# A change to a kernel

A Trainium2 kernel in Tile. Each change is traced through the code before it is run; then its result is given, and at the end why.

## The inputs

From the reference program:

~~~python
D_MODEL = 1024
BATCH = 1
SEQ = 2048
DEPTH = 1
MLA_HEADS = 8
MLA_Q_RANK = 256
MLA_KV_RANK = 128
MLA_NOPE_DIM = 64
MLA_ROPE_DIM = 32
MLA_QK_DIM = MLA_NOPE_DIM + MLA_ROPE_DIM
MLA_V_DIM = 64
MLA_WIDTH = MLA_HEADS * MLA_V_DIM
DSA_HEADS = 8
DSA_KV_HEADS = 2
DSA_HEAD_DIM = 64
DSA_WIDTH = DSA_HEADS * DSA_HEAD_DIM
DSA_ROT_DIM = DSA_HEAD_DIM // 4
IDX_HEADS = 8
IDX_DIM = 32
IDX_ROT_DIM = IDX_DIM // 4
INDEX_TOPK_MAX = 256
ROPE_THETA = 500000.0
Q_BLOCK = 128
NORM_EPS = 1e-6
IN_SPLITS = (
    MLA_Q_RANK, MLA_KV_RANK, MLA_ROPE_DIM, MLA_WIDTH,
    DSA_HEADS * DSA_HEAD_DIM, DSA_KV_HEADS * DSA_HEAD_DIM,
    DSA_KV_HEADS * DSA_HEAD_DIM, DSA_WIDTH,
    IDX_HEADS * IDX_DIM, IDX_DIM, IDX_HEADS,
    D_MODEL, D_MODEL,
)
D_IN = sum(IN_SPLITS)
kernel_name = 'hybrid_mla_dsa_gated_block'
_drawn_inputs = setup_inputs
def setup_inputs(seed: int = 0) -> dict:
    key = jax.random.key(seed)
    ks = jax.random.split(key, 20)
    f32 = jnp.float32
    def w(k, shape, fan_in):
        return jax.random.normal(k, shape, f32) * fan_in ** -0.5
    def g(k, n):
        return 1.0 + 0.01 * jax.random.normal(k, (DEPTH, n), f32)
    x = jax.random.normal(ks[0], (BATCH, SEQ, D_MODEL), f32)
    positions = jnp.broadcast_to(jnp.arange(SEQ, dtype=jnp.int32)[None, :], (BATCH, SEQ))
    return {
        'x': x,
        'positions': positions,
        'norm_gain': g(ks[1], D_MODEL),
        'w_in': w(ks[2], (DEPTH, D_MODEL, D_IN), D_MODEL),
        'b_merge': 0.01 * jax.random.normal(ks[3], (DEPTH, 2, D_MODEL), f32),
        'mla_q_norm': g(ks[4], MLA_Q_RANK),
        'mla_w_uq': w(ks[5], (DEPTH, MLA_Q_RANK, MLA_HEADS * MLA_QK_DIM), MLA_Q_RANK),
        'mla_kv_norm': g(ks[6], MLA_KV_RANK),
        'mla_w_ukv': w(ks[7], (DEPTH, MLA_KV_RANK, MLA_HEADS * (MLA_NOPE_DIM + MLA_V_DIM)), MLA_KV_RANK),
        'mla_q_gain': g(ks[8], MLA_QK_DIM),
        'mla_k_gain': g(ks[9], MLA_QK_DIM),
        'dsa_q_gain': g(ks[10], DSA_HEAD_DIM),
        'dsa_k_gain': g(ks[11], DSA_HEAD_DIM),
        'w_branch_mla': w(ks[12], (DEPTH, MLA_WIDTH, D_MODEL), MLA_WIDTH),
        'w_branch_dsa': w(ks[13], (DEPTH, DSA_WIDTH, D_MODEL), DSA_WIDTH),
        'w_out': w(ks[14], (DEPTH, D_MODEL, D_MODEL), D_MODEL),
    }
def setup_inputs(seed=0):
    import zlib
    import numpy as np
    out = dict(_drawn_inputs(seed))
    spreads = {}
    factors = {'norm_gain': 8.0,
     'b_merge': 43.645,
     'mla_q_norm': 8.0,
     'mla_kv_norm': 8.0,
     'mla_q_gain': 8.0,
     'mla_k_gain': 8.0,
     'dsa_q_gain': 8.0,
     'dsa_k_gain': 8.0}
    for name, (base, spread) in spreads.items():
        noise = np.random.default_rng([zlib.crc32(name.encode()), seed]).standard_normal(out[name].shape)
        drawn = base * np.exp(spread * noise) if base else spread * noise
        out[name] = __import__('jax').numpy.asarray(drawn.astype(out[name].dtype))
    for name, factor in factors.items():
        out[name] = (out[name] * factor).astype(out[name].dtype)
    return out
~~~

## The kernel

This version passes the check below. Parts that the changes do not touch are left out, as marked.

~~~python
from contextlib import ExitStack
from statistics import NormalDist
import numpy as np
import concourse.bass as bass
import concourse.tile as tile
from concourse import mybir
F32 = mybir.dt.float32
F32R = mybir.dt.float32r
BF = mybir.dt.bfloat16
I32 = mybir.dt.int32
U8 = mybir.dt.uint8
AF = mybir.ActivationFunctionType
OP = mybir.AluOpType
AX = mybir.AxisListType.X
PSUM = bass.MemoryType.PSUM
DRAM = bass.MemoryType.DRAM
P = 128
S = 2048
D = 1024
NT = S // P
NG = S // 512
KC = D // P
H = 8
# ... lines 24 to 35 left out
N_GAIN = 1216
# ... lines 37 to 42 left out
class Block:
# ... lines 44 to 46 left out
    def pool(self, stack, name, space=None, side=None):
        kw = {}
        if space is not None:
            kw["space"] = space
        if side is not None:
            kw["side"] = side
        return stack.enter_context(self.tc.tile_pool(name=name, bufs=1, **kw))
    def rsqrt(self, pool, ssq, n, inv, tag, iters=3):
# ... lines 55 to 57 left out
        nc.vector.tensor_scalar(v, ssq, inv, NORM_EPS, op0=OP.mult, op1=OP.add)
        nc.vector.tensor_scalar(y.bitcast(I32), v.bitcast(I32), -0.5, 1597463007.0, op0=OP.mult, op1=OP.add)
        for _ in range(iters):
            nc.vector.scalar_tensor_tensor(t, y, -0.5, v, op0=OP.mult, op1=OP.mult)
            nc.vector.tensor_tensor(t, t, y, op=OP.mult)
            nc.vector.scalar_tensor_tensor(y, t, 1.5, y, op0=OP.add, op1=OP.mult)
        return y
    def rope(self, eng, pool, dst, src, t, heads, half, tag):
        st = 16 // half
        c = self.cos[:, t, ::st][:, None, None, :].to_broadcast([P, heads, 2, half])
        s = self.sin[:, t, ::st][:, None, None, :].to_broadcast([P, heads, 2, half])
        w = pool.tile([P, 2, heads, 2, half], F32, name="rp_" + tag, tag="rp_" + tag)
        x = src.rearrange("p h (a f) -> p h a f", a=2)
        o = dst.rearrange("p h (a f) -> p h a f", a=2)
        eng.tensor_tensor(w[:, 0], x, c, op=OP.mult)
        eng.tensor_tensor(w[:, 1], x, s, op=OP.mult)
        eng.tensor_tensor(o[:, :, 0], w[:, 0, :, 0], w[:, 1, :, 1], op=OP.subtract)
        eng.tensor_tensor(o[:, :, 1], w[:, 0, :, 1], w[:, 1, :, 0], op=OP.add)
    def split(self, eng, hi, lo, src, eng_lo=None):
        if eng is self.nc.scalar:
            eng.activation(hi, src, AF.Copy)
        else:
            eng.tensor_scalar(hi, src, 1.0, 0.0, op0=OP.mult, op1=OP.add)
        (eng_lo or eng).tensor_tensor(lo, src, hi.bitcast(F32), op=OP.subtract)
    def mm3(self, ps, lhi, llo, rhi, rlo, start=True, stop=True):
        mm = self.nc.tensor.matmul
        mm(ps, lhi, rhi, start=start, stop=False)
        mm(ps, lhi, rlo, start=False, stop=False)
        mm(ps, llo, rhi, start=False, stop=stop)
    def move(self, dst, src):
        self.nc.sync.dma_start(dst.bitcast(F32), src.bitcast(F32))
    def dram(self, shape, dtype, name):
        return self.dp.tile(shape, dtype, name=name, tag=name)
    def setup(self):
        nc, a = self.nc, self.a
        cp = self.pool(self.ctx, "consts")
        self.dp = self.pool(self.ctx, "spill", space=DRAM)
        self.cp = cp
        self.gains = cp.tile([P, N_GAIN], F32, name="gains")
        nc.sync.dma_start(self.gains, bcast(a["gains"], N_GAIN))
        self.bm = cp.tile([P, 16], F32, name="bm")
        nc.sync.dma_start(self.bm, a["b_merge"])
        self.guess = cp.tile([P, 2, NT], F32, name="guess")
        nc.sync.dma_start(self.guess, a["guess"])
        pos = cp.tile([P, NT], I32, name="pos")
        nc.sync.dma_start(pos, a["positions"])
        self.ident = cp.tile([P, P], F32, name="ident")
        self.identb = cp.tile([P, P], BF, name="identb")
        self.tri = cp.tile([P, P], F32, name="tri")
        self.trib = cp.tile([P, P], BF, name="trib")
        self.ones = cp.tile([P, 64], F32, name="ones")
        self.iota8 = cp.tile([P, 8], F32, name="iota8")
        self.bad = cp.tile([P, 1], F32, name="bad")
        self.sel = cp.tile([P, 1], F32, name="sel")
        nc.vector.memset(self.ones, 1.0)
        nc.vector.memset(self.bad, 0.0)
        nc.vector.memset(self.sel, SELECTED)
        d = cp.tile([P, P], I32, name="diff")
        nc.gpsimd.iota(d, pattern=[[1, P]], base=0, channel_multiplier=-1)
        nc.vector.tensor_scalar(self.ident, d, 0.0, None, op0=OP.is_equal)
        nc.vector.tensor_scalar(self.identb, d, 0.0, None, op0=OP.is_equal)
        nc.vector.tensor_scalar(self.tri, d, 0.0, NEG, op0=OP.is_gt, op1=OP.mult)
        nc.vector.tensor_scalar(self.trib, d, 0.0, NEG, op0=OP.is_gt, op1=OP.mult)
        i8 = cp.tile([P, 8], I32, name="i8")
        nc.gpsimd.iota(i8, pattern=[[1, 8]], base=0, channel_multiplier=0)
        nc.vector.tensor_copy(self.iota8, i8)
        self.rope_tables(pos)
        self.w_i = cp.tile([P, NT, H], F32, name="w_i")
        self.kpe = cp.tile([P, NT, 33], F32, name="kpe")
        self.kT = cp.tile([P, S], F32R, name="kT")
    def rope_tables(self, pos):
        nc = self.nc
        self.cos = self.cp.tile([P, NT, 16], F32, name="cos")
        self.sin = self.cp.tile([P, NT, 16], F32, name="sin")
        with ExitStack() as st:
            tp = self.pool(st, "trig")
            posf = tp.tile([P, NT], F32, name="posf")
            nc.vector.tensor_copy(posf, pos)
            ang = tp.tile([P, NT, 16], F32, name="ang")
            for i in range(16):
                nc.vector.tensor_scalar(ang[:, :, i], posf, INV_FREQ[i], None, op0=OP.mult)
            for dst, shift in ((self.sin, 0.0), (self.cos, 0.25)):
                k = tp.tile([P, NT, 16], F32, name="k", tag="k", bufs=2)
                r = tp.tile([P, NT, 16], F32, name="r", tag="r", bufs=2)
                nc.vector.tensor_scalar(k, ang, 0.15915494309189535, shift, op0=OP.mult, op1=OP.add)
                nc.vector.tensor_scalar(k, k, 12582912.0, None, op0=OP.add)
                nc.vector.tensor_scalar(k, k, -12582912.0, None, op0=OP.add)
                nc.vector.scalar_tensor_tensor(r, k, -TWO_PI_1, ang, op0=OP.mult, op1=OP.add)
                nc.vector.scalar_tensor_tensor(r, k, -TWO_PI_2, r, op0=OP.mult, op1=OP.add)
                nc.vector.scalar_tensor_tensor(r, k, -TWO_PI_3, r, op0=OP.mult, op1=OP.add)
                if shift:
                    nc.vector.tensor_scalar(r, r, 1.5707963267948966, None, op0=OP.add)
                nc.vector.tensor_scalar(r, r, 3.1415925, -3.1415925, op0=OP.min, op1=OP.max)
                nc.scalar.activation(dst, r, AF.Sin)
    def hidden(self, tok, t):
        nc = self.nc
        x = tok.tile([P, D], F32, name="x", tag="x", bufs=2)
        nc.sync.dma_start(x, self.a["x"][t * P:(t + 1) * P, :])
        junk = tok.tile([P, D], BF, name="xj", tag="xj")
        ssq = tok.tile([P, 1], F32, name="xs", tag="xs", bufs=2)
        nc.scalar.activation(junk, x, AF.Square, accum_out=ssq)
        rstd = self.rsqrt(tok, ssq, 1, 1.0 / D, "x")
        nc.vector.scalar_tensor_tensor(x, x, rstd, self.gnorm, op0=OP.mult, op1=OP.mult)
        h = tok.tile([P, 2, KC, P], F32R, name="h", tag="h", bufs=5)
        for b in range(2):
            ps = self.pp.tile([P, 4, P], F32, name="tr", tag="tr", bufs=3)
# ... lines 164 to 167 left out
        self.move(self.d_h[t], h)
        return h
    def load_w(self, pool, src, n, name, bufs, engines, stage=None):
        nc = self.nc
        hi = pool.tile([P, KC, n], F32R, name=name + "h", tag=name + "h", bufs=bufs)
        lo = pool.tile([P, KC, n], F32R, name=name + "l", tag=name + "l", bufs=bufs)
        for k in range(0, KC, 2):
            st = pool.tile([P, 2, stage or n], F32, name="wst", tag="wst", bufs=3 if stage else 4)[:, :, :n]
            nc.sync.dma_start(st, src[:, k:k + 2, :])
            e = engines[(k // 2) % len(engines)]
            self.split(e[0], hi[:, k:k + 2, :n], lo[:, k:k + 2, :n], st, eng_lo=e[1])
        return hi, lo
    def tok_gemm(self, h, w, n):
        ps = self.pp.tile([P, 512], F32, name="acc", tag="acc", bufs=5)
        for kc in range(KC):
            self.mm3(ps[:, :n], h[:, 0, kc], h[:, 1, kc], w[0][:, kc], w[1][:, kc],
                     start=(kc == 0), stop=(kc == KC - 1))
        return ps
    def post_index(self, tok, t, ps):
# ... lines 187 to 189 left out
        nc.vector.tensor_scalar(self.w_i[:, t], ps[:, 288:296], 1.0 / 16.0, None, op0=OP.mult)
        self.rope(nc.gpsimd, tok, w[:, :, 0:8], w[:, :, 0:8], t, 9, 4, "qi")
        nc.sync.dma_start(self.d_qi[t], w[:, 0:8])
        ks = tok.tile([P, 2, 2, 32], F32R, name="ks", tag="ks", bufs=2)
        k = w[:, 8:9, :].to_broadcast([P, 2, 32])
        nc.vector.tensor_copy(ks[:, :, 0], k)
        nc.vector.tensor_tensor(ks[:, :, 1], k, ks[:, :, 0].bitcast(F32), op=OP.subtract)
        ps2 = self.pp.tile([P, P], F32, name="tr", tag="tr", bufs=3)
        nc.tensor.transpose(ps2, ks.rearrange("p a b f -> p (a b f)").bitcast(F32), self.ident)
        nc.scalar.activation(self.kT[:, t * P:(t + 1) * P], ps2, AF.Copy)
    def post_kv(self, tok, t, ps):
# ... lines 201 to 205 left out
        nc.scalar.activation(junk, w[:, 128:160], AF.Square, accum_out=self.kpe[:, t, 32:33])
        kg = tok.tile([P, 32], F32, name="kg", tag="kg", bufs=2)
        nc.gpsimd.tensor_tensor(kg, w[:, 128:160], self.gains[:, KG_GAIN + 64:KG_GAIN + 96], op=OP.mult)
        self.rope(nc.gpsimd, tok, self.kpe[:, t, None, 0:32], kg[:, None, :], t, 1, 16, "kp")
        self.latent(tok, t, w[:, 0:128], 2, P, C_GAIN + 256, 1)
    def latent(self, tok, t, src, c0, n, gain, nch):
# ... lines 212 to 217 left out
        nc.vector.scalar_tensor_tensor(cn[:, :n], src, rstd, self.gains[:, gain:gain + n],
                                       op0=OP.mult, op1=OP.mult)
        ps = self.pp.tile([P, nch, P], F32, name="tr", tag="tr", bufs=3)
# ... lines 221 to 224 left out
        self.move(self.d_c[t][:, :, c0:c0 + nch], ct[:, :, :nch])
    def post_cq(self, tok, t, ps):
        self.latent(tok, t, ps[:, :256], 0, 256, C_GAIN, 2)
    def post_heads(self, tok, t, ps, part):
# ... lines 229 to 233 left out
        nc.vector.tensor_reduce(ssq, sq, axis=AX, op=OP.add)
# ... lines 235 to 237 left out
        gain = self.gains[:, DSA_GAIN + 320 * part:DSA_GAIN + 320 * part + 320]
# ... lines 239 to 252 left out
        for b in range(0, len(cols), 4):
            ps2 = self.pp.tile([P, 4, P], F32, name="tr", tag="tr", bufs=3)
# ... lines 255 to 276 left out
        ps = self.pp.tile([P, 512], F32, name="acc", tag="acc", bufs=4)
# ... lines 278 to 285 left out
    def scores(self, ip, t):
        nc = self.nc
        W = (t + 1) * P
# ... lines 289 to 323 left out
    def search(self, ip, t, sc):
        nc = self.nc
        v = nc.vector
        W = (t + 1) * P
        N = 512 if t >= 4 else t * P
        tiny = lambda n, name: ip.tile([P, n], F32, name=name, tag=name, bufs=2)
        mask = lambda name: ip.tile([P, 1], I32, name=name, tag=name, bufs=2)
        junk = lambda: ip.tile([P, S], BF, name="bias", tag="bias", bufs=1)
        st = tiny(4, "st")
# ... lines 333 to 354 left out
        for e in range(EVALS):
            sg = tiny(1, "sg")
            nc.scalar.activation(junk()[:, :W], sc[:, :W], AF.Sign, bias=nt, accum_out=sg)
            v.tensor_scalar(d, sg, 0.5, W / 2.0 - TARGET, op0=OP.mult, op1=OP.add)
            ma, mb, mc, md = mask("ma"), mask("mb"), mask("mc"), mask("md")
# ... lines 360 to 363 left out
            v.tensor_scalar(w[:, 0:1], ma, 8.0, -4.0, op0=OP.mult, op1=OP.add)
            v.scalar_tensor_tensor(w[:, 0:1], d, 1.25, w[:, 0:1], op0=OP.mult, op1=OP.add)
            v.scalar_tensor_tensor(w[:, 0:1], w[:, 0:1], ng, nt, op0=OP.mult, op1=OP.add)
            v.tensor_tensor(w[:, 2:4], hi[:, 0:2], lo[:, 0:2], op=OP.subtract)
            v.reciprocal(w[:, 4:5], w[:, 3:4])
            v.scalar_tensor_tensor(w[:, 4:5], w[:, 4:5], -1.0, lo[:, 1:2], op0=OP.mult, op1=OP.mult)
            v.scalar_tensor_tensor(w[:, 1:2], w[:, 2:3], w[:, 4:5], lo[:, 0:1], op0=OP.mult, op1=OP.add)
# ... lines 371 to 376 left out
        m8 = ip.tile([P, S], U8, name="m8", tag="m8")
        v.tensor_scalar(m8[:, :W], sc[:, :W], th[:, 0:1], None, op0=OP.is_gt, op1=OP.add, accum_out=th[:, 1:2])
        v.tensor_scalar(th[:, 2:3], th[:, 1:2], -1.0, TARGET, op0=OP.mult, op1=OP.add)
        v.tensor_scalar(th[:, 3:4], th[:, 2:3], th[:, 2:3], WINDOW * WINDOW, op0=OP.mult, op1=OP.is_gt)
        v.tensor_tensor(self.bad, self.bad, th[:, 3:4], op=OP.max)
        v.copy_predicated(sc[:, :W], m8[:, :W], self.sel.to_broadcast([P, W]))
        for r in range(2):
            v8, pen = tiny(8, "v8"), tiny(8, "pen")
            v.max(v8, sc[:, :W])
            v.tensor_scalar(th[:, 2:3], th[:, 1:2], -1.0, float(TOPK - 8 * r), op0=OP.mult, op1=OP.add)
            v.tensor_scalar(pen, self.iota8, th[:, 2:3], 3.0e38, op0=OP.is_ge, op1=OP.mult)
            v.tensor_tensor(v8, v8, pen, op=OP.add)
            v.match_replace(sc[:, :W], v8, sc[:, :W], SELECTED)
        self.put_mask(ip, t, sc)
    def put_mask(self, ip, t, sc):
        nc = self.nc
        W = (t + 1) * P
        bias = ip.tile([P, S], BF, name="bias", tag="bias", bufs=1)
        nc.vector.tensor_scalar(bias[:, :W], sc[:, :W], SELECTED / 2, NEG, op0=OP.is_gt, op1=OP.mult)
        nc.sync.dma_start(self.d_m[t][:, :W], bias[:, :W])
    def index_unit(self, ip, t):
        nc = self.nc
        if t < 2:
            bias = ip.tile([P, S], BF, name="bias", tag="bias", bufs=1)
# ... lines 401 to 403 left out
            nc.sync.dma_start(self.d_m[t][:, :(t + 1) * P], bias[:, :(t + 1) * P])
            return
        self.search(ip, t, self.scores(ip, t))
    def fallback(self):
        nc = self.nc
        with ExitStack() as st:
            fp = self.pool(st, "fall")
            fps = self.pool(st, "fall_ps", space=PSUM)
            ps = fps.tile([1, 1], F32, name="badps")
            nc.tensor.matmul(ps, self.bad, self.ones[:, 0:1], start=True, stop=True)
            flag = fp.tile([1, 1], I32, name="badi")
            nc.vector.tensor_copy(flag, ps)
            reg = nc.values_load(flag[:1, :1], engines=[mybir.EngineType.DVE, mybir.EngineType.SP],
                                 min_val=0, max_val=P)
            with self.tc.If(reg > 0):
                for t in range(2, NT):
                    W = (t + 1) * P
                    sc = fp.tile([P, S], F32, name="fsc", tag="fsc", bufs=1)
                    nc.sync.dma_start(sc[:, :W], self.d_s[t][:, :W])
                    for r in range(TOPK // 8):
                        v8 = fp.tile([P, 8], F32, name="fv8", tag="fv8", bufs=2)
                        nc.vector.max(v8, sc[:, :W])
                        nc.vector.match_replace(sc[:, :W], v8, sc[:, :W], SELECTED)
                    self.put_mask(fp, t, sc)
    def prepare(self, pr, t):
        nc = self.nc
        c = pr.tile([P, 2, 3, P], F32R, name="pc", tag="pc", bufs=1)
        self.move(c, self.d_c[t])
        chi, clo = c[:, 0], c[:, 1]
        ssq = pr.tile([P, 16], F32, name="pss", tag="pss", bufs=2)
        qk = pr.tile([P, 2, H, 96], F32, name="pqk", tag="pqk", bufs=1)
        sq = pr.tile([P, 768], F32, name="psq", tag="psq", bufs=1)
        for b in range(2):
            ps = self.pp.tile([P, 512], F32, name="acc", tag="acc", bufs=4)
            for k in range(2):
                sl = slice(384 * b, 384 * b + 384)
                self.mm3(ps[:, :384], chi[:, k], clo[:, k], self.uq[0][:, k, sl], self.uq[1][:, k, sl],
# ... lines 441 to 443 left out
        nc.vector.tensor_reduce(ssq[:, 0:8], sq.rearrange("p (h f) -> p h f", h=H), axis=AX, op=OP.add)
        kps = self.pp.tile([P, 512], F32, name="acc", tag="acc", bufs=4)
# ... lines 446 to 448 left out
        nc.scalar.activation(qk[:, 1, :, 0:64], kps.rearrange("p (h f) -> p h f", h=H), AF.Copy)
        nc.vector.tensor_reduce(ssq[:, 8:16], sk[:, :512].rearrange("p (h f) -> p h f", h=H), axis=AX, op=OP.add)
        nc.vector.tensor_scalar(ssq[:, 8:16], ssq[:, 8:16], self.kpe[:, t, 32:33], None, op0=OP.add)
        vps = self.pp.tile([P, 512], F32, name="acc", tag="acc", bufs=4)
        self.mm3(vps, chi[:, 2], clo[:, 2], self.uv[0], self.uv[1])
        va = pr.tile([P, 512], F32, name="pva", tag="pva", bufs=1)
        nc.scalar.activation(va, vps, AF.Copy)
        nc.sync.dma_start(self.d_va[t], va)
        rstd = self.rsqrt(pr, ssq, 16, 1.0 / 96, "p")
        nc.vector.tensor_tensor(qk[:, 0], qk[:, 0], rstd[:, 0:8, None].to_broadcast([P, H, 96]), op=OP.mult)
        nc.vector.tensor_tensor(qk[:, 1, :, 0:64], qk[:, 1, :, 0:64],
                                rstd[:, 8:16, None].to_broadcast([P, H, 64]), op=OP.mult)
        nc.gpsimd.tensor_tensor(qk[:, 1, :, 64:96], self.kpe[:, t, None, 0:32].to_broadcast([P, H, 32]),
                                rstd[:, 8:16, None].to_broadcast([P, H, 32]), op=OP.mult)
        nc.gpsimd.tensor_tensor(qk[:, 0], qk[:, 0],
                                self.gains[:, None, QG_GAIN:QG_GAIN + 96].to_broadcast([P, H, 96]), op=OP.mult)
        nc.gpsimd.tensor_tensor(qk[:, 1, :, 0:64], qk[:, 1, :, 0:64],
                                self.gains[:, None, KG_GAIN:KG_GAIN + 64].to_broadcast([P, H, 64]), op=OP.mult)
        self.rope(nc.gpsimd, pr, qk[:, 0, :, 64:96], qk[:, 0, :, 64:96], t, H, 16, "pq")
        for s in range(2):
            for b in range(2):
                hl = pr.tile([96, 2, 4, P], F32R, name="phl", tag="phl", bufs=2)
                ps = self.pp.tile([P, 4, P], F32, name="tr", tag="tr", bufs=2)
                for k in range(4):
# ... lines 473 to 491 stand in the diff
                    nc.vector.tensor_reduce(mx[:, b:b + 1], ps[:, :n], axis=AX, op=OP.max)
                else:
                    junk = at.tile([P, 512], BF, name="mj", tag="mj", bufs=2)
                    nc.vector.tensor_tensor_reduce(out=junk[:, :n], in0=ps[:, :n],
                                                   in1=mask[i][:, 512 * b:512 * b + n], scale=1.0,
                                                   scalar=-3.0e38, op0=OP.add, op1=OP.max,
                                                   accum_out=mx[:, b:b + 1])
                yield
            if nb > 1:
                nc.vector.tensor_reduce(mx[:, 0:1], mx[:, 0:nb], axis=AX, op=OP.max)
            nc.vector.tensor_scalar(nm[:, i:i + 1], mx[:, 0:1], -1.0, None, op0=OP.mult)
        ps = self.pp.tile([P, 512], F32, name="ap", tag="ap", bufs=2)
# ... lines 504 to 645 stand in the diff
        lo = pool.tile(shape, F32R, name=name + "l")
        n = 0
        for c in range(0, shape[2], piece):
            for k in range(shape[1]):
                sl = slice(c, c + piece)
                w = stage.tile([P, piece], F32, name="wst", tag="wst", bufs=3 if piece > 256 else 4)
                nc.sync.dma_start(w, src[:, k, sl])
                e = engines[n % len(engines)]
                self.split(e[0], hi[:, k, sl], lo[:, k, sl], w, eng_lo=e[1])
                n += 1
        return hi, lo
    def merge(self, mp, u):
        nc = self.nc
        g, q = divmod(u, 2)
        qs = slice(256 * q, 256 * q + 256)
        ogs = []
        for b in range(2):
            o = mp.tile([P, 4, 256], F32, name="mo", tag="mo", bufs=1)
            nc.sync.dma_start(o, self.d_o[b][g][:, :, qs])
            hl = mp.tile([P, 2, 4, 256], F32R, name="ohl%d" % b, tag="ohl%d" % b, bufs=1)
            self.split(nc.scalar, hl[:, 0], hl[:, 1], o, eng_lo=nc.vector)
            ogs.append(hl)
        mh = mp.tile([P, 2, KC, 256], F32R, name="mh", tag="mh", bufs=1)
        for c in range(KC):
            sl = slice(c * P, (c + 1) * P)
            prod = []
            for b in range(2):
                ps = self.pp.tile([P, 256], F32, name="br", tag="br", bufs=4)
                for k in range(4):
                    self.mm3(ps, self.wb[b][0][:, k, sl], self.wb[b][1][:, k, sl], ogs[b][:, 0, k], ogs[b][:, 1, k],
                             start=(k == 0), stop=(k == 3))
                sg = mp.tile([P, 256], F32, name="sg", tag="sg", bufs=4)
                nc.sync.dma_start(sg, self.d_f[8 + 8 * b + c][g][:, qs])
                nc.vector.tensor_tensor(sg, ps, sg, op=OP.mult)
                prod.append(sg)
            nc.gpsimd.tensor_tensor(prod[0], prod[0], prod[1], op=OP.add)
            self.split(nc.scalar, mh[:, 0, c], mh[:, 1, c], prod[0], eng_lo=nc.gpsimd)
        for i in range(2):
            t = 2 * u + i
            for n in range(2):
                x = mp.tile([P, 512], F32, name="mx", tag="mx", bufs=3)
                nc.sync.dma_start(x, self.a["x"][t * P:(t + 1) * P, n * 512:(n + 1) * 512])
                ps = self.pp.tile([P, 512], F32, name="ou", tag="ou", bufs=4)
                for k in range(KC):
                    sl = slice(i * P, (i + 1) * P)
                    ns = slice(n * 512, (n + 1) * 512)
                    self.mm3(ps, mh[:, 0, k, sl], mh[:, 1, k, sl], self.wo[0][:, k, ns], self.wo[1][:, k, ns],
                             start=(k == 0), stop=(k == KC - 1))
                nc.vector.tensor_tensor(x, ps, x, op=OP.add)
                nc.sync.dma_start(self.out[t * P:(t + 1) * P, n * 512:(n + 1) * 512], x)
    def run(self):
        nc, a = self.nc, self.a
        self.setup()
        self.d_h = [self.dram([P, 2, KC, P], F32, "d_h%d" % t) for t in range(NT)]
        self.d_qi = [self.dram([P, H, 32], F32, "d_qi%d" % t) for t in range(NT)]
        self.d_c = [self.dram([P, 2, 3, P], F32, "d_c%d" % t) for t in range(NT)]
        self.d_qb = [self.dram([P, H, P], F32, "d_qb%d" % t) for t in range(NT)]
        self.d_kd = [self.dram([P, 2, P], F32, "d_kd%d" % t) for t in range(NT)]
        self.d_kl = [self.dram([64, 2, P], F32, "d_kl%d" % t) for t in range(NT)]
        self.d_vb = [self.dram([P, P], F32, "d_vb%d" % t) for t in range(NT)]
        self.d_q = [self.dram([96, 2, H, P], F32, "d_q%d" % t) for t in range(NT)]
        self.d_k = [self.dram([96, 2, H, P], F32, "d_k%d" % t) for t in range(NT)]
        self.d_va = [self.dram([P, 512], F32, "d_va%d" % t) for t in range(NT)]
        self.d_m = [self.dram([P, S], BF, "d_m%d" % t) for t in range(NT)]
        self.d_s = [self.dram([P, S], F32, "d_s%d" % t) for t in range(NT)]
        self.d_f = [[self.dram([P, 512], F32, "d_f%d_%d" % (c, g)) for g in range(NG)] for c in range(24)]
        self.d_o = [[self.dram([P, 4, 512], F32, "d_o%d_%d" % (b, g)) for g in range(NG)] for b in range(2)]
        with ExitStack() as s1:
            self.pp = self.pool(s1, "psA", space=PSUM)
            tok = self.pool(s1, "tok")
            self.project_tokens(tok)
        with ExitStack() as si:
            ip = self.pool(si, "index", side="right")
# ... lines 719 to 740 stand in the diff
        nc, a = self.nc, self.a
        self.gnorm = tok.tile([P, D], F32, name="gnorm")
        nc.sync.dma_start(self.gnorm, bcast(a["norm_gain"], D))
        posts = (self.post_index, self.post_kv, self.post_cq,
                 lambda tk, t, ps: self.post_heads(tk, t, ps, 0), lambda tk, t, ps: self.post_heads(tk, t, ps, 1))
        ws = [None] * 5
        both = ((nc.gpsimd, nc.gpsimd), (nc.scalar, nc.vector))
        for g in range(NG):
            hs = [self.hidden(tok, 4 * g + i) for i in range(4)]
            for n, post in enumerate(posts):
                if g == 0:
                    ws[n] = self.load_w(tok, a["w_t%d" % n], CHUNKS[n], "w%d" % n, 1, both, stage=320)
                for i in range(4):
                    post(tok, 4 * g + i, self.tok_gemm(hs[i], ws[n], CHUNKS[n]))
    def project_features(self, fp, ip):
        nc, a = self.nc, self.a
        pool_only = ((nc.gpsimd, nc.gpsimd),)
        self.uq = self.wide_split(fp, a["w_uq"], [P, 2, 768], "uq", fp, 256, pool_only)
        self.uk = [w[:, 0] for w in self.wide_split(fp, a["w_uk"], [P, 1, 512], "uk", fp, 256, pool_only)]
        self.uv = [w[:, 0] for w in self.wide_split(fp, a["w_uv"], [P, 1, 512], "uv", fp, 256, pool_only)]
        done = 0
        for hf in range(2):
            hT = self.load_h(fp, hf)
            for c in range(0, 24, 2):
# ... lines 765 to 768 left out
                while done * 24 < 16 * (12 * hf + c // 2 + 1):
                    self.index_unit(ip, done)
                    self.prepare(fp, done)
                    done += 1
# ... lines 773 to 775 left out
def search_guess():
    n = NormalDist()
    z = np.zeros(S)
    g = np.zeros(S)
    for q in range(TOPK, S):
        z[q] = n.inv_cdf(1.0 - TARGET / (q + 1))
        g[q] = 1.0 / ((q + 1) * n.pdf(z[q]))
    both = np.stack([z, g]).reshape(2, NT, P)
# ... lines 784 to 787 left out
def layout(i):
# ... lines 789 to 792 left out
    c_q, c_kv, k_pe, gate_a, q_b, k_b, v_b, gate_b, q_i, k_i, w_i, m_a, m_b = part
    w_t = [(q_i, k_i, w_i), (c_kv, k_pe, v_b), (c_q,), (q_b[:, :320],), (q_b[:, 320:], k_b)]
    w_f = np.concatenate([gate_a, gate_b, m_a, m_b], 1)
    ukv = np.asarray(i["mla_w_ukv"])[0].reshape(P, H, 128)
    g = [np.asarray(i[n])[0] for n in ("mla_q_norm", "mla_kv_norm", "mla_q_gain", "mla_k_gain",
                                        "dsa_q_gain", "dsa_k_gain")]
    g = g[:4] + [g[4]] * H + [g[5]] * 2
    return {
        "x": c(np.asarray(i["x"])[0]),
        "positions": c(np.asarray(i["positions"])[0].reshape(NT, P).T),
        "norm_gain": c(np.asarray(i["norm_gain"])[0]),
        "gains": c(np.concatenate(g)),
        "b_merge": c(np.asarray(i["b_merge"])[0].reshape(16, P).T),
        "guess": search_guess(),
        **{"w_t%d" % n: c(rows(np.concatenate(m, 1))) for n, m in enumerate(w_t)},
# ... lines 808 to 811 left out
        "w_br": c(np.stack([rows(np.asarray(i[n])[0]) for n in ("w_branch_mla", "w_branch_dsa")])),
        "w_out": c(rows(np.asarray(i["w_out"])[0])),
    }
def build(nc, arrays):
    a = {n: nc.dram_tensor("in_" + n, v.shape, mybir.dt.from_np(v.dtype), kind="ExternalInput").ap()
         for n, v in arrays.items()}
    out = nc.dram_tensor("out_0_dram", (S, D), F32, kind="ExternalOutput").ap()
    with tile.TileContext(nc, schedule_with_timeline_sim=True) as tc, ExitStack() as ctx:
        Block(ctx, tc, a, out).run()
def kernel(**inputs):
    import concourse.bacc as bacc
    from concourse.bass_utils import run_bass_kernel_spmd
# ... lines 824 to 827 left out
    return r.results[0]["out_0_dram"].reshape(1, S, D)
~~~

## The check

Each version is built for the chip and then run in the instruction-level simulator with its race detector on. The run must end, and the outputs must be finite and agree with the reference within bounds. A version can fail by a data race, a semaphore race, a deadlock, NaN or inf, wrong values, a read of memory that it has not written, or a refusal by the build. The simulator fills memory that was never written with NaN and refuses most reads of bytes that still belong to an earlier tile. Tile gives a tile its slot at its first write; tiles of one tag take their slots in the order in which the code first writes them, while other ready work may be reordered; a deadlock over slots is found when the kernel is built.

## Change 1, to the kernel above

~~~diff
--- before.py
+++ after.py
@@ -473,19 +473,18 @@
                     nc.tensor.transpose(ps[:96, k], qk[:, s, 4 * b + k], self.ident)
                 self.split(nc.scalar, hl[:, 0], hl[:, 1], ps[:96], eng_lo=nc.vector)
                 self.move((self.d_q, self.d_k)[s][t][:, :, 4 * b:4 * b + 4], hl)
-    def row_max(self, at, g, qhi, khi, mask, dst):
-        nc = self.nc
+    def row_max(self, g, q, k, mask, dst):
+        nc, at = self.nc, self.at
         nm = at.tile([P, 4], F32, name="nm", tag="nm", bufs=4)
         for i in range(4):
             W = (4 * g + i + 1) * P
-            nb = (W + 511) // 512
+            nb = g + 1
             mx = at.tile([P, 4], F32, name="mx", tag="mx", bufs=4)
             for b in range(nb):
                 n = min(512, W - 512 * b)
                 ps = self.pp.tile([P, 512], F32, name="ap", tag="ap", bufs=2)
                 diag = mask is None and b == nb - 1
-                nc.tensor.matmul(ps[:, :n], qhi[:, i * P:(i + 1) * P], khi[:, 512 * b:512 * b + n],
-                                 start=True, stop=not diag)
+                nc.tensor.matmul(ps[:, :n], q[:, i * P:(i + 1) * P], k(b)[:, :n], start=True, stop=not diag)
                 if diag:
                     nc.tensor.matmul(ps[:, n - P:n], self.identb, self.trib, start=False, stop=True)
                 if mask is None:
@@ -504,142 +503,164 @@
         for i in range(4):
             nc.tensor.transpose(ps[0:1, i * P:(i + 1) * P], nm[:, i:i + 1], self.ident)
         nc.scalar.activation(dst, ps[0:1, :], AF.Copy)
-    def attend(self, at, g, stp, vals, scale, mask, done):
-        nc = self.nc
-        nk = 4 * g + 4
-        o = self.pp.tile([P, 512], F32, name="o", tag="o", bufs=2)
-        acc = [at.tile([P, 512], F32, name="acc%d" % hh, tag="acc%d" % hh, bufs=2) for hh in range(2)]
-        for j in range(nk):
-            i0 = max(0, j - 4 * g)
-            n0 = i0 * P
-            pts = []
-            for hh in range(2):
-                ps = self.pp.tile([P, 512], F32, name="st", tag="st", bufs=4)
-                ops = stp(hh, j, n0)
-                for n, (l, r) in enumerate(ops):
-                    nc.tensor.matmul(ps[:, n0:], l, r, start=(n == 0),
-                                     stop=(n == len(ops) - 1 and mask is None and j < 4 * g))
-                if mask is None:
-                    if j >= 4 * g:
-                        nc.tensor.matmul(ps[:, n0:n0 + P], self.trib, self.identb, start=False, stop=True)
-                else:
-                    for i in range(i0, 4):
-                        nc.tensor.matmul(ps[:, i * P:(i + 1) * P], mask[i][:, j * P:(j + 1) * P], self.identb,
-                                         start=False, stop=(i == 3))
-                pt = at.tile([P, 512], F32, name="pt", tag="pt", bufs=6)
-                nc.scalar.activation(pt[:, n0:], ps[:, n0:], AF.Exp, scale=scale)
-                pts.append(pt)
-                eng = nc.vector if (j + hh) % 3 == 2 else nc.gpsimd
-                if j == 0:
-                    eng.tensor_scalar(acc[hh], pt, 1.0, 0.0, op0=OP.mult, op1=OP.add)
-                else:
-                    eng.tensor_tensor(acc[hh][:, n0:], acc[hh][:, n0:], pt[:, n0:], op=OP.add)
-            for hh in range(2):
-                nc.tensor.matmul(o[64 * hh:64 * hh + 64, n0:], vals(hh, j), pts[hh][:, n0:],
-                                 start=(j == 0), stop=(j == nk - 1))
-            yield
-        l = self.pp.tile([P, 512], F32, name="ap", tag="ap", bufs=2)
+        yield
+    def scores_t(self, u, j, fill):
+        nc, at = self.nc, self.at
+        g, mask = u["g"], u["mask"]
+        i0 = max(0, j - 4 * g)
+        n0 = i0 * P
+        pts = []
         for hh in range(2):
-            nc.tensor.matmul(l[64 * hh:64 * hh + 64, :], self.ones, acc[hh], start=True, stop=True)
+            ps = self.pp.tile([P, 512], F32, name="st", tag="st", bufs=3)
+            ops = u["st"](hh, j, n0)
+            for n, (l, r) in enumerate(ops):
+                nc.tensor.matmul(ps[:, n0:], l, r, start=(n == 0),
+                                 stop=(n == len(ops) - 1 and mask is None and j < 4 * g))
+            if mask is None:
+                if j >= 4 * g:
+                    nc.tensor.matmul(ps[:, n0:n0 + P], self.trib, self.identb, start=False, stop=True)
+            else:
+                for i in range(i0, 4):
+                    nc.tensor.matmul(ps[:, i * P:(i + 1) * P], mask[i][:, j * P:(j + 1) * P], self.identb,
+                                     start=False, stop=(i == 3))
+            pt = at.tile([P, 512], F32, name="pt", tag="pt", bufs=6)
+            nc.scalar.activation(pt[:, n0:], ps[:, n0:], AF.Exp, scale=u["scale"])
+            pts.append(pt)
+            acc = u["acc"][hh]
+            eng = nc.vector if (j + hh) % 3 == 2 else nc.gpsimd
+            if j == 0:
+                eng.tensor_scalar(acc, pt, 1.0, 0.0, op0=OP.mult, op1=OP.add)
+            else:
+                eng.tensor_tensor(acc[:, n0:], acc[:, n0:], pt[:, n0:], op=OP.add)
+            fill()
+        return pts, n0
+    def values(self, u, j, pts, n0):
+        if j == 0:
+            u["o"] = self.pp.tile([P, 512], F32, name="o", tag="o", bufs=3)
+        for hh in range(2):
+            self.nc.tensor.matmul(u["o"][64 * hh:64 * hh + 64, n0:], u["v"](hh, j), pts[hh][:, n0:],
+                                  start=(j == 0), stop=(j == u["nk"] - 1))
+    def finish(self, u):
+        nc, at = self.nc, self.at
+        l = self.pp.tile([P, 512], F32, name="o", tag="o", bufs=3)
+        for hh in range(2):
+            nc.tensor.matmul(l[64 * hh:64 * hh + 64, :], self.ones, u["acc"][hh], start=True, stop=True)
+        gt = at.tile([P, 512], F32, name="gt", tag="gt", bufs=2)
+        nc.sync.dma_start(gt, self.d_f[4 * u["branch"] + u["p"]][u["g"]])
         rl = at.tile([P, 512], F32, name="rl", tag="rl", bufs=2)
+        og = at.tile([P, 512], F32, name="og", tag="og", bufs=2)
         for i in range(4):
-            nc.vector.reciprocal(rl[:, i * P:(i + 1) * P], l[:, i * P:(i + 1) * P])
-        done(o, rl)
-    def gated(self, at, branch, p, g, o, rl):
-        nc = self.nc
-        gt = at.tile([P, 512], F32, name="gt", tag="gt", bufs=2)
-        nc.sync.dma_start(gt, self.d_f[4 * branch + p][g])
+            sl = slice(i * P, (i + 1) * P)
+            nc.vector.reciprocal(rl[:, sl], l[:, sl])
         nc.gpsimd.tensor_tensor(rl, rl, gt, op=OP.mult)
-        og = at.tile([P, 512], F32, name="og", tag="og", bufs=2)
-        nc.vector.tensor_tensor(og, o, rl, op=OP.mult)
-        nc.sync.dma_start(self.d_o[branch][g][:, p], og)
+        nc.vector.tensor_tensor(og, u["o"], rl, op=OP.mult)
+        nc.sync.dma_start(self.d_o[u["branch"]][u["g"]][:, u["p"]], og)
     def pipeline(self, units):
-        body, steps = None, 0
-        for head in units + [None]:
-            nxt, g = None, 0
+        late = []
+        ready = None
+        for n in range(len(units) + 1):
+            u, ready = ready, None
+            head = units[n]() if n < len(units) else None
+            state = {"left": 0}
             if head is not None:
-                head, g = head
-            pieces = 8 * (g + 1) + 2
-            done = 0
-            for k, _ in enumerate(body or ()):
-                while done * (steps + 1) < pieces * (k + 1):
-                    nxt = self.advance(head, nxt)
-                    done += 1
-            while head is not None and nxt is None:
-                nxt = self.advance(head, nxt)
-            body, steps = nxt, 4 * g + 4
-    @staticmethod
-    def advance(head, nxt):
-        if head is None or nxt is not None:
-            return nxt
-        try:
-            next(head)
-        except StopIteration as e:
-            return e.value
-        return None
-    def mla_unit(self, at, p, g):
-        nc = self.nc
+                spec = next(head)
+                total = 8 * (spec["g"] + 1) + 2
+                state["left"] = total
+            def take():
+                if state["left"] > 0:
+                    state["left"] -= 1
+                    next(head)
+            if u is not None:
+                nk = u["nk"]
+                slots = 2 * max(1, nk - 2)
+                count = [0]
+                def fill():
+                    count[0] += 1
+                    while head is not None and state["left"] > 0 and \
+                            (total - state["left"]) * slots < total * count[0]:
+                        take()
+                for j in range(nk):
+                    pts, n0 = self.scores_t(u, j, fill)
+                    for f in [f for at, f in late if at <= j]:
+                        f()
+                    late = [(at, f) for at, f in late if at > j]
+                    late.append((0, lambda u=u, j=j, pts=pts, n0=n0: self.values(u, j, pts, n0)))
+                late.append((2, lambda u=u: self.finish(u)))
+            while state["left"] > 0:
+                take()
+            if head is not None:
+                for _ in head:
+                    pass
+                ready = spec
+        for _, f in late:
+            f()
+    def mla_unit(self, mp, p, g):
+        nc, at = self.nc, self.at
         if g == 0:
-            K = at.tile([97, 2, 2, S], F32R, name="K", tag="K", bufs=2)
-            V = at.tile([P, NT, P], F32, name="V", tag="V", bufs=2)
-            self.KV = K, V
-            nc.gpsimd.memset(K[96:97, 0].bitcast(F32), 1.0)
-            for t in range(NT):
-                self.move(K[0:96, :, :, t * P:(t + 1) * P], self.d_k[t][:, :, 2 * p:2 * p + 2])
-                nc.sync.dma_start(V[:, t], self.d_va[t][:, p * P:(p + 1) * P])
-        K, V = self.KV
-        Q = at.tile([97, 2, 2, 512], F32R, name="Q", tag="Q", bufs=2)
+            self.K, self.V = [], []
+        K = mp.tile([97, 2, 2, 512], F32R, name="K", tag="K", bufs=6)
+        V = mp.tile([P, 4, P], F32, name="V", tag="V", bufs=6)
+        Q = mp.tile([97, 2, 2, 512], F32R, name="Q", tag="Q", bufs=2)
+        nc.gpsimd.memset(K[96:97, 0].bitcast(F32), 1.0)
         for i in range(4):
-            self.move(Q[0:96, :, :, i * P:(i + 1) * P], self.d_q[4 * g + i][:, :, 2 * p:2 * p + 2])
+            t, sl = 4 * g + i, slice(i * P, (i + 1) * P)
+            self.move(K[0:96, :, :, sl], self.d_k[t][:, :, 2 * p:2 * p + 2])
+            self.move(Q[0:96, :, :, sl], self.d_q[t][:, :, 2 * p:2 * p + 2])
+            nc.sync.dma_start(V[:, i], self.d_va[t][:, p * P:(p + 1) * P])
+        self.K.append(K)
+        self.V.append(V)
+        Ks, Vs = list(self.K), list(self.V)
+        def st(hh, j, n0):
+            b, i = divmod(j, 4)
+            ks = slice(i * P, (i + 1) * P)
+            return [(Ks[b][:, 0, hh, ks], Q[:, 0, hh, n0:]),
+                    (Ks[b][0:96, 0, hh, ks], Q[0:96, 1, hh, n0:]),
+                    (Ks[b][0:96, 1, hh, ks], Q[0:96, 0, hh, n0:])]
+        def v(hh, j):
+            return Vs[j // 4][:, j % 4, 64 * hh:64 * hh + 64]
+        yield self.unit(0, p, g, st, v, 96.0 ** -0.5, None)
         for hh in range(2):
-            yield from self.row_max(at, g, Q[0:96, 0, hh], K[0:96, 0, hh], None, Q[96:97, 0, hh])
-        def stp(hh, j, n0):
-            ks = slice(j * P, (j + 1) * P)
-            return [(K[:, 0, hh, ks], Q[:, 0, hh, n0:]),
-                    (K[0:96, 0, hh, ks], Q[0:96, 1, hh, n0:]),
-                    (K[0:96, 1, hh, ks], Q[0:96, 0, hh, n0:])]
-        def vals(hh, j):
-            return V[:, j, 64 * hh:64 * hh + 64]
-        return self.attend(at, g, stp, vals, 96.0 ** -0.5, None, lambda o, rl: self.gated(at, 0, p, g, o, rl))
-    def dsa_load(self, at):
-        nc = self.nc
-        self.Kd = at.tile([P, 2, S], F32R, name="Kd")
-        self.Kl = at.tile([65, 2, S], F32R, name="Kl")
-        self.Vb = at.tile([P, NT, P], F32, name="Vb")
+            yield from self.row_max(g, Q[0:96, 0, hh], lambda b: Ks[b][0:96, 0, hh], None, Q[96:97, 0, hh])
+    def unit(self, branch, p, g, st, v, scale, mask):
+        acc = [self.at.tile([P, 512], F32, name="acc%d" % h, tag="acc%d" % h, bufs=2) for h in range(2)]
+        return {"branch": branch, "p": p, "g": g, "nk": 4 * g + 4, "st": st, "v": v, "scale": scale,
+                "mask": mask, "acc": acc}
+    def dsa_load(self, dp):
+        nc = self.nc
+        self.Kd = dp.tile([P, 2, S], F32R, name="Kd")
+        self.Kl = dp.tile([65, 2, S], F32R, name="Kl")
+        self.Vb = dp.tile([P, NT, P], F32, name="Vb")
         nc.gpsimd.memset(self.Kl[64:65].bitcast(F32), 1.0)
         for t in range(NT):
             self.move(self.Kd[:, :, t * P:(t + 1) * P], self.d_kd[t])
             self.move(self.Kl[0:64, :, t * P:(t + 1) * P], self.d_kl[t])
             nc.sync.dma_start(self.Vb[:, t], self.d_vb[t])
-    def dsa_unit(self, at, g, p):
+    def dsa_unit(self, dp, g, p):
         nc = self.nc
         if p == 0:
-            self.mask = self.dsa_mask(at, g)
+            self.mask = []
+            for i in range(4):
+                w = (4 * g + i + 1) * P
+                m = dp.tile([P, S], BF, name="mask", tag="mask", bufs=5)
+                nc.sync.dma_start(m[:, :w], self.d_m[4 * g + i][:, :w])
+                self.mask.append(m)
         mask = self.mask
         kv = p // 2
-        Q1 = at.tile([P, 2, 512], F32R, name="Q1", tag="Q1", bufs=2)
-        Q2 = at.tile([65, 2, 512], F32R, name="Q2", tag="Q2", bufs=2)
+        Q1 = dp.tile([P, 2, 512], F32R, name="Q1", tag="Q1", bufs=2)
+        Q2 = dp.tile([65, 2, 512], F32R, name="Q2", tag="Q2", bufs=2)
         for i in range(4):
             src = self.d_qb[4 * g + i][:, 2 * p:2 * p + 2]
             self.move(Q1[:, :, i * P:(i + 1) * P], src)
             self.move(Q2[0:64, :, i * P:(i + 1) * P], src[0:64])
+        def st(hh, j, n0):
+            ks = slice(j * P, (j + 1) * P)
+            return [(self.Kd[:, kv, ks], Q1[:, hh, n0:]), (self.Kl[:, kv, ks], Q2[:, hh, n0:])]
+        def v(hh, j):
+            return self.Vb[:, j, 64 * kv:64 * kv + 64]
+        yield self.unit(1, p, g, st, v, 64.0 ** -0.5, mask)
         for hh in range(2):
-            yield from self.row_max(at, g, Q1[0:64, hh], self.Kd[0:64, kv], mask, Q2[64:65, hh])
-        def stp(hh, j, n0):
-            ks = slice(j * P, (j + 1) * P)
-            return [(self.Kd[:, kv, ks], Q1[:, hh, n0:]),
-                    (self.Kl[:, kv, ks], Q2[:, hh, n0:])]
-        def vals(hh, j):
-            return self.Vb[:, j, 64 * kv:64 * kv + 64]
-        return self.attend(at, g, stp, vals, 64.0 ** -0.5, mask, lambda o, rl: self.gated(at, 1, p, g, o, rl))
-    def dsa_mask(self, at, g):
-        out = []
-        for i in range(4):
-            w = (4 * g + i + 1) * P
-            m = at.tile([P, S], BF, name="mask", tag="mask", bufs=6)
-            self.nc.sync.dma_start(m[:, :w], self.d_m[4 * g + i][:, :w])
-            out.append(m)
-        return out
+            yield from self.row_max(g, Q1[0:64, hh], lambda b: self.Kd[0:64, kv, 512 * b:512 * b + 512], mask,
+                                    Q2[64:65, hh])
     def wide_split(self, pool, src, shape, name, stage, piece, engines):
         nc = self.nc
         hi = pool.tile(shape, F32R, name=name + "h")
@@ -719,22 +740,28 @@
             with ExitStack() as s2:
                 self.pp = self.pool(s2, "psB", space=PSUM)
                 self.project_features(self.pool(s2, "feat"), ip)
-            with ExitStack() as s3:
-                self.pp = self.pool(s3, "psC", space=PSUM)
-                at = self.pool(s3, "mla")
-                self.pipeline([(self.mla_unit(at, p, g), g) for p in range(4) for g in range(NG)])
         self.fallback()
+        with ExitStack() as s4, ExitStack() as s5:
+            self.pp = self.pool(s5, "psC", space=PSUM)
+            dp = self.pool(s5, "dsa", side="right")
+            self.at = self.pool(s5, "att")
+            s6 = ExitStack()
+            mp = self.pool(s6, "mla")
+            def to_dsa():
+                self.dsa_load(dp)
+                yield from self.dsa_unit(dp, 0, 0)
+            with self.tc.manual_schedule(engines={mybir.EngineType.PE}):
+                units = [lambda p=p, g=g: self.mla_unit(mp, p, g) for p in range(4) for g in range(NG)]
+                units += [to_dsa] + [lambda p=p, g=g: self.dsa_unit(dp, g, p)
+                                     for g in range(NG) for p in range(4) if g or p]
+                self.pipeline(units)
+            s6.close()
         with ExitStack() as s4:
-            wp = self.pool(s4, "wbranch", side="right")
-            with ExitStack() as s5:
-                self.pp = self.pool(s5, "psD", space=PSUM)
-                at = self.pool(s5, "dsa")
-                self.dsa_load(at)
-                self.wb = [self.wide_split(wp, a["w_br"][b], [P, 4, D], "wb%d" % b, wp, 512, ((nc.gpsimd, nc.gpsimd),)) for b in range(2)]
-                self.pipeline([(self.dsa_unit(at, g, p), g) for g in range(NG) for p in range(4)])
             self.pp = self.pool(s4, "psE", space=PSUM)
             mp = self.pool(s4, "merge")
-            self.wo = self.wide_split(mp, a["w_out"], [P, KC, D], "wo", mp, 512, ((nc.gpsimd, nc.gpsimd), (nc.scalar, nc.vector)))
+            engines = ((nc.gpsimd, nc.gpsimd), (nc.scalar, nc.vector))
+            self.wb = [self.wide_split(mp, a["w_br"][b], [P, 4, D], "wb%d" % b, mp, 512, engines) for b in range(2)]
+            self.wo = self.wide_split(mp, a["w_out"], [P, KC, D], "wo", mp, 512, engines)
             for u in range(8):
                 self.merge(mp, u)
     def project_tokens(self, tok):
~~~

### Trace

1. The hunks in order.
   - `row_max`: takes `self.at`, a key accessor `k(b)`, `nb = g + 1`, and yields once more at the end. Tags nm, mx, mj and PSUM tag `ap` (2 buffers).
   - `attend` becomes `scores_t` (tag `st`, now 3 buffers; pt 6), `values` (tag `o`, 3 buffers) and `finish` (its `l` moves from `ap` to `o`; gt, rl, og).
   - `pipeline`: head pieces are taken inside `fill()`; values and finish are deferred through `late`.
   - `mla_unit`: K, V, Q per 512 columns, 6/6/2 buffers.
   - `dsa_load` and `dsa_unit`: pool dp; mask goes from 6 buffers to 5.
   - `run`: pools att, mla and dsa live together under `manual_schedule(engines={PE})`; the branch weights move to merge.

2. PSUM: ap 2 + st 3 + o 3 = 8 tiles of [128,512] fp32, one bank each, which is all 8 banks. psB closes before psC opens. It fits.

3. SBUF in bytes per partition.
   - consts: gains 4864, bm 64, guess 128, pos 64, ident and tri 1024, identb and trib 512, ones 256, iota8 and i8 64, bad and sel 64 padded, diff 512, w_i 512, kpe 2112, kT 8192, cos and sin 2048: 20416.
   - dsa: Kd 16384, Kl 16384, Vb 8192, mask 5 × 4096 = 20480, Q1 8192, Q2 8192: 77824.
   - att: nm 128, mx 128, mj 2048, acc 8192, pt 12288, gt, rl and og 12288: 35072.
   - mla: K 6 × 8192 = 49152, V 12288, Q 16384: 77824.
   - Sum 211136. The Trainium skill gives about 208 KiB usable, 212992. About 1.8 KiB remains by the printed tiles.

4. Piece count. `row_max` yields 4(g+1) times in its loops and once at the end; two heads give 8(g+1)+2, equal to `total = 8 * (spec["g"] + 1) + 2`. The closing `for _ in head` only exhausts the generator. With `head` None, `fill` stops at its first test, so `total` is not read unset.

5. Are K slots reused too early? Head (p+1,2) writes the seventh K, in the slot of (p,0). The last reader of that tile is body (p,3), which runs while the head is (p+1,0). The deferred V reads run at j=0 of body (p+1,0), while the head is (p+1,1). All precede head (p+1,2) in code. Q with 2 buffers holds head and body only. Row 96 of K is set by the memset; row 96 of Q is set by the final `activation(dst, ...)` before the unit becomes `ready`.

6. pt, acc and o. `values` for j runs at j+1, so four pt tiles are live out of six. `finish` of unit n-1 runs at j=2 of body n, before acc of n+1 is first written. The o order is o(n-1), l(n-2), o(n), l(n-1), o(n+1): the last takes a slot whose last reader is in `finish(n-1)`, already emitted. No cycle arises from these tags.

7. Mask slots. `dsa_unit` with p == 0 writes four new tiles: `m = dp.tile([P, S], BF, name="mask", tag="mask", bufs=5)` followed by its DMA. These are emitted at the first `next(head)`. For head (g=1,p=0) the body is (g=0,p=3), whose `mask` is the list of g=0, four tiles in four of the five slots. New mask 0 takes the fifth slot. New mask 1 needs an old g=0 tile to be released, and none can be before its last reader in body (0,3). Can the PE reach those readers?

8. Body (0,3): nk=4, `slots = 2 * max(1, nk - 2)` = 4. Head g=1: total = 18. At j=0, hh=0, `scores_t` issues the st matmuls including `mask[i][:, j * P:(j + 1) * P]` for i=0..3, then calls `fill()`. With count 1 the loop takes while taken × 4 < 18, so it takes 5 pieces before hh=1 is emitted.

9. Those five pieces, with nb=2, are:
   - piece 1: i=0, b=0; piece 2: i=0, b=1
   - piece 3: i=1, b=0; piece 4: i=1, b=1
   - piece 5: i=2, b=0

   Each writes one `ap` tile by matmul, read by `tensor_tensor_reduce(... in0=ps[:, :n], in1=mask[i][...])` on the Vector engine. Pieces 1 and 2 need new mask 0, which is loaded. Pieces 3 and 4 take the two `ap` slots that 1 and 2 free. Piece 5 needs the slot of piece 3, whose reader needs new mask 1.

10. New mask 1 waits for the release of an old g=0 mask. All four old masks are still to be read by `scores_t` at j=0, hh=1: i0 = 0, so `for i in range(i0, 4)` touches masks 0 to 3. Those matmuls come after piece 5 in the code. Could the PE run them first? With no fixed order it could, since they use a different tag, `st`. But the whole pipeline is inside `with self.tc.manual_schedule(engines={mybir.EngineType.PE})`, whose name and argument say that PE instructions keep the written order. The Trainium skill also states that MATMULs start and complete in program order, so no hardware reordering helps.

11. The cycle: PE matmul of piece 5 → `ap` slot of piece 3 → Vector reduce with new mask 1 → its DMA → an old mask slot → PE mask matmuls of (0,3), j=0, hh=1 → behind piece 5 on PE. Could new mask 1 use another slot? Five slots hold four old tiles and new mask 0, so none is left. The old pipeline had the same overlap with 6 buffers but no fixed PE order, so hh=1 could go ahead there.

12. Does anything earlier stop the run? The mla units and dsa heads (0,0) to (0,3) do not cross a mask group while the old masks are in use: (0,0) is the first use of the tag. Head to_dsa overlaps an mla body that has no mask. The `o` accumulation uses disjoint 64-partition halves, so hh=1 with `start` does not clear the quadrants of hh=0. No fault is met there.

13. Remaining places. In merge, wb and wo (32 KiB per high/low pair half) replace pools that are closed by then; `mo`, `ohl` and the others are unchanged, and the wb halves (4 × 16 KiB) previously stayed live beside the same merge pool. `gt` reads d_f tiles written in psB. `s6.close()` ends mla, the newest left pool, first.

14. Weighing: the space margin in step 3 is thin but fits. The cycle in step 11 needs the fixed PE order, with piece 5 ahead of hh=1, the two `ap` slots and the five mask slots; it does not depend on timing. Slots are given as the kernel is built, so the forecast is that the scheduler finds no instruction able to proceed at the g=0 to g=1 mask change and reports a deadlock. The remaining doubt is the exact meaning of `manual_schedule`, whose body is not printed.

Verdict before the run: it deadlocks (chance of passing: 8 in 100).

### Result

The version deadlocked.

~~~text
DeadlockException: Deadlock detected!
Tile mask_22362 (needed by I-22363, InstDMACopy from kernel.py::645) is waiting for a slot of tag 'mask' (without tag= or offset=, a tile's tag is its name) of pool 'dsa' (bufs=5); all of that tag's slots are held by mask_21504, mask_21506, mask_21508, mask_21510, mask_22360.
Tile Q1_22573 (needed by I-22575, InstDMACopy from kernel.py::88) is waiting for a slot of tag 'Q1' (without tag= or offset=, a tile's tag is its name) of pool 'dsa' (bufs=2); all of that tag's slots are held by Q1_22195, Q1_22368.
Tile Q2_22574 (needed by I-22576, InstDMACopy from kernel.py::88) is waiting for a slot of tag 'Q2' (without tag= or offset=, a tile's tag is its name) of pool 'dsa' (bufs=2); all of that tag's slots are held by Q2_22196, Q2_22369.
Tile ap_22414 (needed by I-22415, InstMatmult from kernel.py::487) is waiting for a slot of tag 'ap' (without tag= or offset=, a tile's tag is its name) of pool 'psC' (bufs=2); all of that tag's slots are held by ap_22403, ap_22407.
Tile gt_22997 (needed by I-22998, InstDMACopy from kernel.py::549) is waiting for a slot of tag 'gt' (without tag= or offset=, a tile's tag is its name) of pool 'att' (bufs=2); all of that tag's slots are held by gt_22544, gt_22704.
If the tiles on a line above must be live at the same time, raise bufs= for their tag or give some of them another tag.
  line 853, in kernel: build(nc, arrays)
  line 846, in build: with tile.TileContext(nc, schedule_with_timeline_sim=True) as tc, ExitStack() as ctx:
~~~

## Trying a fix

Step 11 found it: `ap_22414` is piece 5, `ap_22403` and `ap_22407` are pieces 3 and 4, `mask_22362` is new mask 1, and `mask_22360` is new mask 0 in the fifth slot. Pieces must follow the body wherever the masks change; more slots exceed step 3's margin.

~~~diff
--- before.py
+++ after.py
@@ -578,4 +578,5 @@
                     count[0] += 1
                     while head is not None and state["left"] > 0 and \
+                            (u["mask"] is None or u["mask"] is spec["mask"]) and \
                             (total - state["left"]) * slots < total * count[0]:
                         take()
~~~

At the three mask changes `fill` now takes nothing; `while state["left"] > 0` emits the pieces after every old mask read, so those slots can be released. Units that share a list, the MLA units and `to_dsa` still interleave. No tile is added and `late` keeps its order. The remaining risk is a second fault that the deadlock hid, such as the thin space margin or a race; a pass looks likely. Chance of passing: 83 in 100.

The patched version passed the check.

The run confirms that the cycle is gone; it was not on a chip. The patch cures the fault but orders more than needed: "Pieces must follow the body" is too strong, since pieces that read only new mask 0 need no old slot. It gives up the interleaving of head pieces with the body at the three mask changes; the loads of the head still stand before the body. The Q1, Q2 and gt waits in the message stand behind the cycle: the last readers of the held tiles need PE work that comes after piece 5.

## Why change 1 failed

The message gives the deciding rule: a tile waits until a slot of its tag is free. The fixed PE order is read from the code's call.

Before the change, six slots would have served group 0 to 1 even with PE held to code order. At group 1 to 2 they would not have: after j=2 of body (1,3) nine pieces were out, the last three on new mask 2, while old mask 0 was read until j=4. There the free PE order protected the code.

On a chip. The build stops while the instructions are being ordered, so no program exists and nothing reaches a chip.

The trace in hindsight. The forecast was right, and by the right cause; steps 7 to 11 decided it.

Step 11 is false for group 0 to 1 in "no fixed PE order, so hh=1 could go ahead there". The old `attend` emitted both hh before its `yield`, so hh=1 already stood ahead of the head pieces. After j=0 four pieces came (i=0 and 1), which the two spare slots served. Old mask 0, last read at j=0, was then free for new mask 2, and old mask 1, last read at j=1, for new mask 3. The free order was needed at group 1 to 2, and by the same count at group 2 to 3, where eleven pieces were out after j=3 and old mask 0 was read until j=8.

Step 10 guessed the meaning of `manual_schedule`; the deadlock supports that reading, and so does the pass of the patched version, which moves only the place of the head pieces in the code. The sums in step 3 recount correctly. Step 13's 32 KiB per half holds for `wo` only: a half of `wb`, [P, 4, D] in four-byte elements, is 16 KiB, as the same step says further on. The slip has no bearing on the forecast.

To carry over. When a change fixes one engine's order and interleaves the next unit's work with the body, count the slots of each shared tag at every interleaving point: old tiles still to be read later in that order, plus the new tiles that the interleaved work must have before that engine can go on.
